# A change to a kernel

A Trainium2 kernel in raw Bass. Each change is traced through the code before it is run; then its result is given, and at the end why.

## The inputs

From the reference program:

~~~python
D_MODEL = 2048
BATCH = 1
SEQ = 256
DEPTH = 2
MEM_LEN = 256
HEAD_DIM = 128
N_MIX_HEADS = 12
N_MEM_HEADS = 4
MIX_WIDTH = N_MIX_HEADS * HEAD_DIM
MEM_WIDTH = N_MEM_HEADS * HEAD_DIM
CAT_WIDTH = MIX_WIDTH + MEM_WIDTH
Q_LORA = 512
KV_LORA = 512
QK_NOPE = 128
QK_ROPE = 64
V_HEAD = HEAD_DIM
ROPE_THETA = 10000.0
Q_BLOCK = 128
MLA_MIX_IN = Q_LORA + KV_LORA + QK_ROPE
MLA_IN = MLA_MIX_IN + MEM_WIDTH
CONV_WIDTH = 4
CHUNK = 64
GDN_MIX_IN = 4 * MIX_WIDTH + 2 * N_MIX_HEADS
GDN_IN = GDN_MIX_IN + MEM_WIDTH
D_FF = 4 * D_MODEL
ALPHA = (2 * DEPTH) ** 0.25
BETA_INIT = (8 * DEPTH) ** -0.25
N_MLA = (DEPTH + 1) // 2
N_GDN = DEPTH // 2
LN_EPS = 1e-5
RMS_EPS = 1e-6
kernel_name = "hybrid_mla_gdn_deepnorm_memory"
_drawn_inputs = setup_inputs
def setup_inputs(seed: int = 0) -> dict:
    key = jax.random.key(seed)
    ks = jax.random.split(key, 24)
    f32 = jnp.float32
    nrm = lambda k, shape, scale: jax.random.normal(k, shape, f32) * scale
    gain = lambda k, shape: 1.0 + 0.02 * jax.random.normal(k, shape, f32)
    offset = jax.random.randint(ks[2], (BATCH, 1), 0, 1024, dtype=jnp.int32)
    positions = (offset + jnp.arange(SEQ, dtype=jnp.int32)[None, :]).astype(jnp.int32)
    dt = jnp.exp(jax.random.uniform(ks[11], (N_GDN, N_MIX_HEADS), f32, np.log(1e-3), np.log(1e-1)))
    return {
        "x": jax.random.normal(ks[0], (BATCH, SEQ, D_MODEL), f32),
        "mem": jax.random.normal(ks[1], (BATCH, MEM_LEN, D_MODEL), f32),
        "positions": positions,
        "mla_w_in": nrm(ks[3], (N_MLA, D_MODEL, MLA_IN), D_MODEL ** -0.5),
        "mla_q_norm": gain(ks[4], (N_MLA, Q_LORA)),
        "mla_w_uq": nrm(ks[5], (N_MLA, Q_LORA, N_MIX_HEADS * (QK_NOPE + QK_ROPE)), Q_LORA ** -0.5),
        "mla_kv_norm": gain(ks[6], (N_MLA, KV_LORA)),
        "mla_w_ukv": nrm(ks[7], (N_MLA, KV_LORA, N_MIX_HEADS * (QK_NOPE + V_HEAD)), KV_LORA ** -0.5),
        "gdn_w_in": nrm(ks[8], (N_GDN, D_MODEL, GDN_IN), D_MODEL ** -0.5),
        "gdn_conv": nrm(ks[9], (N_GDN, CONV_WIDTH, 3 * MIX_WIDTH), CONV_WIDTH ** -0.5),
        "gdn_a_log": jnp.log(jax.random.uniform(ks[10], (N_GDN, N_MIX_HEADS), f32, 1.0, 16.0)),
        "gdn_dt_bias": dt + jnp.log(-jnp.expm1(-dt)),
        "gdn_o_norm": gain(ks[12], (N_GDN, HEAD_DIM)),
        "mem_w_kv": nrm(ks[13], (DEPTH, D_MODEL, 2 * MEM_WIDTH), D_MODEL ** -0.5),
        "w_out": nrm(ks[14], (DEPTH, CAT_WIDTH, D_MODEL), CAT_WIDTH ** -0.5 * BETA_INIT),
        "ln1_g": gain(ks[15], (DEPTH, D_MODEL)),
        "ln1_b": nrm(ks[16], (DEPTH, D_MODEL), 0.02),
        "mlp_w1": nrm(ks[17], (DEPTH, D_MODEL, D_FF), D_MODEL ** -0.5),
        "mlp_w2": nrm(ks[18], (DEPTH, D_FF, D_MODEL), D_FF ** -0.5 * BETA_INIT),
        "ln2_g": gain(ks[19], (DEPTH, D_MODEL)),
        "ln2_b": nrm(ks[20], (DEPTH, D_MODEL), 0.02),
    }
def setup_inputs(seed=0):
    import zlib
    import numpy as np
    out = dict(_drawn_inputs(seed))
    spreads = {}
    factors = {'mla_q_norm': 8.0,
     'mla_kv_norm': 8.0,
     'gdn_o_norm': 29.021,
     'mem': 3.629,
     'mem_w_kv': 3.543}
    for name, (base, spread) in spreads.items():
        noise = np.random.default_rng([zlib.crc32(name.encode()), seed]).standard_normal(out[name].shape)
        drawn = base * np.exp(spread * noise) if base else spread * noise
        out[name] = __import__('jax').numpy.asarray(drawn.astype(out[name].dtype))
    for name, factor in factors.items():
        out[name] = (out[name] * factor).astype(out[name].dtype)
    return out
~~~

## The kernel

This version passes the check below. Parts that the changes do not touch are left out, as marked.

~~~python
from contextlib import ExitStack
import numpy as np
import concourse.bass as bass
from concourse import mybir
F32 = mybir.dt.float32
F32R = mybir.dt.float32r
BF16 = mybir.dt.bfloat16
I32 = mybir.dt.int32
ACT = mybir.ActivationFunctionType
ALU = mybir.AluOpType
AX = mybir.AxisListType
P = 128
D = 2048
S = 256
TT = S // P
KT = D // P
NH = 12
# ... lines 18 to 20 left out
ROPE = 64
# ... lines 22 to 29 left out
NEG = -1e30
# ... lines 31 to 40 left out
GH = 4
HG = NH // GH
CHUNK = 64
# ... lines 44 to 46 left out
LEVELS = 6
# ... lines 48 to 61 left out
    at, n = {}, 0
    for name, k in stages:
        at[name] = n
# ... lines 65 to 89 left out
def place(nc):
# ... lines 91 to 93 left out
    def at(name, shape, dt, offset):
        size = int(np.prod(shape[1:])) * (2 if dt == BF16 else 4)
        assert offset + size <= end, name
        buffer = nc.alloc_sbuf_tensor_at(name, shape, dt, offset=offset)
        return buffer, offset + (size + 31) // 32 * 32
# ... lines 99 to 108 left out
    b.ident, o = at("ident", [P, P], F32, o)
    b.identb, o = at("identb", [P, P], BF16, o)
# ... lines 111 to 119 left out
    b.sums, o = at("sums", [P, 2, TT], F32, o)
    b.rinv, o = at("rinv", [P, 2, TT], F32, o)
    b.xf, o = at("xf", [P, 2, 2 * S], F32, o)
    b.km, o = at("km", [P, NM, S], F32, o)
    b.vm, o = at("vm", [P, TT, NM * P], F32, o)
    b.qm, o = at("qm", [P, NM, S], F32, o)
    stage = o
# ... lines 127 to 133 stand in the diff
    b.gcum, o = at("gcum", [P, TT, NH], F32, o)
    b.eg, o = at("eg", [P, TT, NH], F32, o)
    b.ek, o = at("ek", [P, TT, NH], F32, o)
    b.el, o = at("el", [P, NC, NH], F32, o)
    b.gt, o = at("gt", [P, 2, TT, NH], F32, o)
    b.arow, o = at("arow", [P, TT, 2 * NH], F32, o)
# ... lines 140 to 164 stand in the diff
    b.th, r = at("th", [P, GH, S], F32, h_region + KT * S * 4 + 12 * S * 4)
    b.ch, o = at("ch", [P, 8, S], F32R, stage)
    b.cl, o = at("cl", [P, 8, S], F32R, o)
    b.qn, o = at("qn", [P, NH, S], F32, o)
# ... lines 169 to 192 left out
    b.relu, o = at("relu", [P, 2, UP * S], F32, stage)
# ... lines 194 to 256 left out
        self.masks_set = signal("masks_set")
# ... lines 258 to 282 left out
        self.kd_set = signal("kd_set")
# ... lines 284 to 292 left out
        self.p_gb = signal("p_gb")
        self.d_diff = signal("d_diff")
        self.a_dec = signal("a_dec")
        self.p_l = signal("p_l")
        self.d_nt = signal("d_nt")
        self.p_aq = signal("p_aq")
        self.d_aq = signal("d_aq")
        self.bm_set = signal("bm_set")
        self.p_y = signal("p_y")
        self.a_y = signal("a_y")
        self.d_x = signal("d_x")
        self.d_xt = signal("d_xt")
        self.p_z = signal("p_z")
        self.p_zt = signal("p_zt")
        self.p_xt = signal("p_xt")
        self.p_w = signal("p_w")
        self.a_w = signal("a_w")
        self.p_u = signal("p_u")
# ... lines 311 to 332 left out
def build(nc, x, mem, positions_, mla_w_in, mla_q_norm, mla_w_uq, mla_kv_norm, mla_w_ukv, gdn_w_in, gdn_conv,
          gdn_a_log, gdn_dt_bias, gdn_o_norm, mem_w_kv, w_out, ln1_g, ln1_b, mlp_w1, mlp_w2, ln2_g, ln2_b, out):
    with ExitStack() as ctx:
        b = place(nc)
        sem = Semaphores(lambda name: ctx.enter_context(nc.semaphore(name)))
        quad_ps = [ctx.enter_context(nc.psum_tensor(f"quad{i}", [P, 4, 512], F32)) for i in range(2)]
        panel_ps = [quad_ps[i][:, 0:2, :] for i in range(2)]
        turn_ps = [quad_ps[0][:, 2 + i, :] for i in range(2)]
# ... lines 341 to 353 left out
        def _(sp):
# ... lines 355 to 375 left out
            def small_inputs():
# ... lines 377 to 384 left out
                sp.dma_start(b.alog[:, :], gdn_a_log.to_broadcast((P, NH))).then_inc(sem.gate_in, 16)
                sp.dma_start(b.dtb[:, :], gdn_dt_bias.to_broadcast((P, NH))).then_inc(sem.gate_in, 16)
                sp.dma_start(b.pos[:, :], positions_[0].rearrange("(t p) -> p t", p=P)).then_inc(sem.pos_in, 16)
            def gain_rows(g, o):
                sp.dma_start(b.gb[:, 0, :], g.to_broadcast((P, D))).then_inc(sem.gb_in, 16)
                sp.dma_start(b.gb[:, 1, :], o.to_broadcast((P, D))).then_inc(sem.gb_in, 16)
# ... lines 391 to 466 left out
        def _(pe):
            def panel_t(p, c0, chunks, ah, al, ready, off=0, poff=0, part=None):
# ... lines 469 to 472 left out
                for ci in range(first, after):
# ... lines 474 to 477 left out
                    for j in range(4):
                        o = ps[:, j // 2, (j % 2) * S:(j % 2 + 1) * S]
                        cols = slice(j * P, (j + 1) * P)
                        for k in range(CK):
# ... lines 482 to 484 left out
                            nc.tensor.matmul(o, b.whi[:, slot, k, cols], ah[:, kt, :], start=start, stop=False,
                                             skip_group_check=True)
                            nc.tensor.matmul(o, b.whi[:, slot, k, cols], al[:, kt, :], start=False, stop=False,
                                             skip_group_check=True)
# ... lines 489 to 542 left out
            def panel_short(p, c, ready):
# ... lines 544 to 547 left out
                for k in range(KT):
                    half = k % 2
# ... lines 550 to 556 left out
            def short_rows(src, then):
                for t in range(TT):
                    for half in range(2):
                        eye = b.ident[:, half * ROPE:(half + 1) * ROPE].unsqueeze(1).to_broadcast((P, 2, ROPE))
# ... lines 561 to 563 left out
                last.then_inc(then, 1)
# ... lines 565 to 638 left out
            def scores(n, causal, q, k, rope):
# ... lines 640 to 645 left out
                for t in range(TT):
# ... lines 647 to 650 left out
                    if rope:
                        half, pair = rope
# ... lines 653 to 665 left out
            def values(n, v):
# ... lines 667 to 669 left out
                blocks = key_blocks(n)
# ... lines 671 to 835 left out
            side_ps = [pt_ps, o_ps]
            def chunk_bank(j):
                return (side_ps[0], turn_ps[0], side_ps[1], side_ps[0])[j]
            def conv_turns(g, i):
                p = PANEL_AT[f"q{g}"] + i
                pe.wait_ge(sem.cv_set, 3 * g + i + 1)
                for t in range(TT):
                    for h in range(GH):
                        last = nc.tensor.transpose(panel_ps[p % 2][:, t, h * P:(h + 1) * P],
                                                   b.cv[:, h, t * P:(t + 1) * P], b.ident[:, :])
                last.then_inc(sem.cv_t, 1)
            def each(f, bank, then):
# ... lines 848 to 853 stand in the diff
                for i in range(i0, i0 + n):
                    if i < PANEL:
                        panel_r(PANEL_AT[f"z{g}"], CHUNK_AT[f"z{g}"], PANEL, b.xh, b.xl, after_turn("ln2_0"),
                                part=(i, i + 1))
# ... lines 858 to 860 left out
            def gdn(g):
# ... lines 862 to 864 left out
                for t in tiles:
# ... lines 866 to 870 left out
                    each(lambda h, o, s_: nc.tensor.transpose(o, b.kr[:, t, h, :], b.ident[:, :]), turn_ps[t], sem.p_kt)
                for t in tiles:
# ... lines 873 to 875 left out
                    each(lambda h, o, s_: nc.tensor.transpose(o, b.kb[:, t, h, :], b.ident[:, :]), side_ps[t], sem.p_kbt)
                beside(g, 2)
                for t in tiles:
                    pe.wait_ge(sem.a_kt, n0 + t + 1)
                    each(lambda h, o, s_: nc.tensor.transpose(o, b.qr[:, t, h, :], b.ident[:, :]), turn_ps[t], sem.p_qt)
# ... lines 881 to 892 stand in the diff
                    pe.wait_ge(sem.a_qt, n0 + t + 1)
                    each(lambda h, o, s_: nc.tensor.transpose(o, b.qr[:, t, h, :], b.ident[:, :]), turn_ps[t], sem.p_qdt)
                conv_turns(g, 2)
# ... lines 896 to 907 stand in the diff
                    for t in tiles:
# ... lines 909 to 925 stand in the diff
                    for t in tiles:
# ... lines 927 to 946 stand in the diff
                    t, c = j // 2, j % 2
                    r = slice(CHUNK * c, CHUNK * (c + 1))
                    ro = out_half(j)
                    m = g * NC + j
                    state = b.st[:, j % 2]
                    bank = chunk_bank(j)
                    if j:
# ... lines 954 to 958 left out
                        each(lambda h, o, s_: nc.tensor.matmul(o, b.wq[:, t, h, 2 * c:2 * c + 2, :].rearrange("p a i -> p (a i)"),
                                                               state[:, h, :], start=s_, stop=False, skip_group_check=True),
                             bank, sem.p_vn)
                        beside(g, 6 + LEVELS - 1 + j)
                    pe.wait_ge(sem.d_vn, m + 1)
                    if j < NC - 1:
                        each(lambda h, o, s_: nc.tensor.matmul(o, b.kr[r, t, h, :], b.vn[r, 0, h, :], start=s_, stop=True,
# ... lines 966 to 972 stand in the diff
                if g == HG - 1:
                    return
                turned_panel(f"k{g + 1}", 0, 4)
                turn_rows(g, turn_ps)
# ... lines 977 to 986 left out
            pe.wait_ge(sem.masks_set, 1)
            pe.wait_ge(sem.turn_f, TURN_AT["gdn0"])
            glog = b.glog[:, :, :].rearrange("p t h -> p (t h)")
            nc.tensor.matmul(turn_ps[0][:, 0:TT * NH], b.tri[:, :], glog, start=True, stop=True)
            nc.tensor.matmul(turn_ps[0][:, 32:32 + TT * NH], b.blk[:, :], glog, start=False, stop=True,
                             skip_group_check=True)
            for j in range(NC):
                c = CHUNK * (j % 2)
                last = nc.tensor.matmul(turn_ps[1][:, j * NH:(j + 1) * NH], b.blk[:, c:c + 1].to_broadcast((P, P)),
                                        b.glog[:, j // 2, :], start=j == 0, stop=True, skip_group_check=True)
# ... lines 997 to 1016 left out
        def _(act):
            def split(c, off=0):
# ... lines 1019 to 1023 left out
                nc.scalar.activation(b.whi[:, c % NSPLIT], b.raw[:, slot], ACT.Copy).then_inc(sem.hi_ready, 1)
            fed = [0]
            def feed(k):
                for _ in range(k):
                    if fed[0] < CHUNKS:
                        split(fed[0])
                        fed[0] += 1
# ... lines 1031 to 1036 left out
            def split_turn(g, dst, kt):
                act.wait_ge(sem.turn_f, g + 1)
                nc.scalar.activation(dst[:, kt:kt + 2, :].rearrange("p k s -> p (k s)"), b.xf[:, g % 2, :],
                                     ACT.Copy).then_inc(sem.turn_hi, 1)
# ... lines 1041 to 1087 left out
            nc.scalar.activation(b.kcol[:, :, :].rearrange("p a s -> p (a s)"), banks("kr")[:, 0, :], ACT.Copy).then_inc(sem.panel_free, 1)
            act.wait_ge(sem.kr_t, 1)
            nc.scalar.activation(b.krow[:, :, :, :].rearrange("p t a c -> p (t a c)"), pt_ps[:, 0:S],
                                 ACT.Copy).then_inc(sem.kr_rows, 1)
# ... lines 1092 to 1118 left out
            def rotated_out(g):
                act.wait_ge(sem.rot_t, g + 2)
                nc.scalar.activation(b.qrt[:, 2 * g:2 * g + 2, :].rearrange("p k s -> p (k s)"), pt_ps[:, :],
                                     ACT.Copy).then_inc(sem.rot_out, 1)
# ... lines 1123 to 1130 left out
            def probs_out(n):
# ... lines 1132 to 1135 left out
                nc.scalar.activation(b.probt[:, n % 2, 0:width], pt_ps[:, 0:width], ACT.Copy).then_inc(sem.pt_out, 1)
            def head_hi(n):
                act.wait_ge(sem.o_done, n + 1)
                nc.scalar.activation(b.hh[:, head_tile(n % KT), :], o_ps[:, 0:S], ACT.Copy).then_inc(sem.o_hi, 1)
# ... lines 1140 to 1174 left out
            def mlp_group(l, name, g, last_group=False, after_split=None):
                c0, off = CHUNK_AT[name], g * GCH
                for u in range(2 * UP):
# ... lines 1178 to 1188 left out
                    nc.scalar.activation(b.low[:, :, :], quad_ps[(PANEL_AT[name] + u) % 2][:, :, S:2 * S],
                                         ACT.Copy).then_inc(sem.low_out, 1)
                    split(c0 + NSPLIT + u * PANEL + PANEL - 1, off)
                    act.wait_ge(sem.sq_done, g * UP + (m + 1))
                    nc.scalar.activation(b.hh[:, 4 * u:4 * u + 4, :].rearrange("p k s -> p (k s)"),
                                         b.relu[:, u % 2, :], ACT.Copy).then_inc(sem.hid_hi, 1)
# ... lines 1195 to 1225 left out
            nc.scalar.activation(b.abcol[:, :, :].rearrange("p a s -> p (a s)"), banks("ab")[:, 0, :], ACT.Copy).then_inc(sem.panel_free, 1)
            act.wait_ge(sem.ab_t, 1)
            nc.scalar.activation(b.arow[:, :, :], pt_ps[:, 0:S].rearrange("p (t c) -> p t c", t=TT)[:, :, 0:2 * NH],
                                 ACT.Copy).then_inc(sem.ab_rows, 1)
# ... lines 1230 to 1272 left out
            def z_rows(g):
                panel_end(f"z{g}")
                act.wait_ge(sem.cv_set, 3 * g + 3)
                zr = b.zr[:, :, :, :].rearrange("p t h c -> p t (h c)")
# ... lines 1277 to 1280 left out
                nc.scalar.activation(b.th[:, :, :].rearrange("p h s -> p (h s)"),
                                     b.zr[:, :, :, :].rearrange("p t h c -> p (t h c)"), ACT.Tanh).then_inc(sem.z_tanh, 1)
            def bank_out(dst, t, ps, then, scale=1.0):
                nc.scalar.activation(dst[:, t].rearrange("p h c -> p (h c)"), ps[t][:, :], ACT.Copy,
                                     scale=scale).then_inc(then, 1)
            side_ps = [pt_ps, o_ps]
            def chunk_bank(j):
                return (side_ps[0], turn_ps[0], side_ps[1], side_ps[0])[j]
            def gdn(g):
                n0 = g * TT
                def keys_out():
                    feed(2)
                    for t in range(TT):
                        act.wait_ge(sem.p_kt, n0 + t + 1)
                        bank_out(b.kt, t, turn_ps, sem.a_kt)
                    for t in range(TT):
                        act.wait_ge(sem.p_kbt, n0 + t + 1)
                        bank_out(b.kbt, t, side_ps, sem.a_kbt)
                conv(g, 2, keys_out)
                feed(1)
                for t in range(TT):
                    act.wait_ge(sem.p_qt, n0 + t + 1)
                    bank_out(b.qt, t, turn_ps, sem.a_qt)
# ... lines 1304 to 1307 left out
                for t in range(TT):
                    act.wait_ge(sem.p_qdt, n0 + t + 1)
                    nc.scalar.activation(b.wq[:, t, :, 1:3, :], turn_ps[t][:, :].rearrange("p (h c i) -> p h c i", h=GH, c=2),
                                         ACT.Copy).then_inc(sem.a_qdt, 1)
                rows_out(g, 2)
                feed(2)
                for l in range(LEVELS):
# ... lines 1315 to 1321 stand in the diff
                    nc.scalar.activation(b.wq[:, t, :, 0:4:3, :], turn_ps[t][:, :].rearrange("p (h c i) -> p h c i", h=GH, c=2),
                                         ACT.Copy, scale=-1.0).then_inc(sem.a_w, 1)
                z_rows(g)
                for j in range(NC):
                    if j:
                        feed(1)
                    r = slice(CHUNK * (j % 2), CHUNK * (j % 2 + 1))
                    act.wait_ge(sem.p_o, g * NC + j + 1)
                    nc.scalar.activation(b.orow[r, j // 2].rearrange("p h c -> p (h c)"), chunk_bank(j)[out_half(j), :],
                                         ACT.Copy).then_inc(sem.a_o, 1)
# ... lines 1332 to 1336 left out
                for k in range(2):
                    split_turn(TURN_AT[f"gdn{g}"] + k, b.hh, g * GH + 2 * k)
# ... lines 1339 to 1355 left out
            def rows_hi(i):
                if i == 3:
                    for k in range(2):
                        split_turn(TURN_AT[f"gdn{HG - 1}"] + k, b.hh, (HG - 1) * GH + 2 * k)
# ... lines 1360 to 1364 left out
        def _(dve):
            steps = [0]
            def link(ins):
                steps[0] += 1
                ins.then_inc(sem.dve_step, 1)
                dve.wait_ge(sem.dve_step, steps[0])
# ... lines 1371 to 1375 left out
            def feed(k):
                for _ in range(k):
                    if fed[0] < CHUNKS:
                        split(fed[0])
                        fed[0] += 1
# ... lines 1381 to 1453 left out
            def row_norm(i, name, row):
                dve.wait_ge(sem.panel_free, PANEL_AT[name] + 1)
                link(nc.vector.tensor_tensor(b.csq[:, :, :], row[:, :, :], row[:, :, :], ALU.mult))
                nc.vector.tensor_reduce(b.css[:, i, :], b.csq[:, :, :], AX.X, ALU.add).then_inc(sem.c_sum, 1)
# ... lines 1458 to 1501 left out
            def add(name, u, t, c, first):
# ... lines 1503 to 1525 left out
            def last_rows(name, u, halves, g=0, first=True):
# ... lines 1527 to 1536 left out
                nc.vector.tensor_scalar(b.rs[:, :], b.mv[:, :, 1], LN_EPS, None, ALU.add).then_inc(sem.ln_mv, 1)
            def gained(t, c):
                return nc.vector.tensor_tensor(b.z[:, t, c], b.z[:, t, c], b.gb[:, 0, c], ALU.mult)
            def final_rows(name, u, halves, g):
# ... lines 1541 to 1546 left out
                def sums(t):
                    link(rows(1, t))
                    link(nc.vector.bn_aggr(b.mv[:, t, :], b.stats[:, t, :, :].rearrange("p a c -> p (a c)")))
                    nc.vector.tensor_scalar(b.rs[:, t:t + 1], b.mv[:, t, 1:2], LN_EPS, None, ALU.add).then_inc(sem.ln_mv, 1)
# ... lines 1551 to 1559 left out
                def scaled(t, j, add_):
                    c = slice(j * CN, (j + 1) * CN)
                    nc.vector.scalar_tensor_tensor(out=b.z[:, t, c], in0=b.z[:, t, c], scalar=b.rs[:, t:t + 1], in1=add_,
                                                   op0=ALU.mult, op1=ALU.add).then_inc(sem.fin, 1)
# ... lines 1564 to 1649 left out
            def mlp_group(l, name, g, first=False, stats=False, last_group=False, after_split=None):
                c0, off = CHUNK_AT[name], g * GCH
                for u in range(2 * UP):
# ... lines 1653 to 1665 left out
                    if u < UP:
# ... lines 1667 to 1669 left out
                        s_ = b.relu[:, u % 2, :]
                        nc.vector.tensor_tensor(s_.rearrange("p (k s) -> p k s", s=S),
                                                quad_ps[(PANEL_AT[name] + u) % 2][:, :, 0:S], b.low[:, :, :],
                                                ALU.add).then_inc(sem.panel_free, 1)
# ... lines 1674 to 1734 left out
            nc.vector.tensor_scalar(b.glog[:, :, :], g0, -1.0, None, ALU.mult).then_inc(sem.gates_set, 1)
            feed(3)
            dve.wait_ge(sem.p_gc, 1)
            gcum = b.gcum[:, :, :].rearrange("p t h -> p (t h)")
# ... lines 1739 to 1741 left out
            nc.vector.tensor_copy(b.el[:, :, :].rearrange("p j h -> p (j h)"),
                                  turn_ps[1][:, 0:NC * NH]).then_inc(sem.gcum_set, 1)
            def conv(g, i, splits=0, between=lambda: None):
# ... lines 1745 to 1747 left out
                for j in range(TAPS - 1):
                    shift = TAPS - 1 - j
                    for h in range(GH):
                        blk = i * NH + g * GH + h
# ... lines 1752 to 1761 left out
                nc.vector.scalar_tensor_tensor(out=b.cv[:, :, :].rearrange("p h s -> p (h s)"),
                                               in0=b.th[:, :, :].rearrange("p h s -> p (h s)"), scalar=1.0,
                                               in1=b.cv[:, :, :].rearrange("p h s -> p (h s)"), op0=ALU.add,
                                               op1=ALU.mult).then_inc(sem.cv_set, 1)
            def flat(x_):
                return x_[:, :, :, :].rearrange("p t h c -> p (t h c)")
            def heads(x_):
                return x_[:, :, :, :].rearrange("p t h c -> p (t h) c")
            def per_head(x_, g):
                return x_[:, :, g * GH:(g + 1) * GH].unsqueeze(3).to_broadcast((P, TT, GH, P))
            def factor(i):
                return b.ss[:, i, :].rearrange("p (t h) -> p t h", t=TT).unsqueeze(3).to_broadcast((P, TT, GH, P))
            side_ps = [pt_ps, o_ps]
            def chunk_bank(j):
                return (side_ps[0], turn_ps[0], side_ps[1], side_ps[0])[j]
            def times(out_, x_, y_):
                return nc.vector.tensor_tensor(out_, x_, y_, ALU.mult)
            def unit_rows(g):
                feed(1)
                dve.wait_ge(sem.g_rs, g + 1)
                link(times(b.kr[:, :, :, :], b.kr[:, :, :, :], factor(1)))
                times(b.qr[:, :, :, :], b.qr[:, :, :, :], factor(0)).then_inc(sem.kn_set, 1)
                times(b.kb[:, :, :, :], b.kr[:, :, :, :], per_head(b.beta, g)).then_inc(sem.kb_set, 1)
            def gdn(g):
                n0 = g * TT
                feed(1)
                for t in range(TT):
                    dve.wait_ge(sem.p_qt, n0 + t + 1)
# ... lines 1790 to 1797 stand in the diff
                times(b.vr[:, :, :, :], b.vr[:, :, :, :], per_head(b.beta, g))
                feed(1)
# ... lines 1800 to 1814 stand in the diff
                times(b.kb[:, :, :, :], b.kb[:, :, :, :], per_head(b.eg, g))
                for t in range(TT):
                    dve.wait_ge(sem.a_y, g * LEVELS * TT + t + 1)
                    nc.vector.tensor_tensor(b.xi[:, t], b.ys[:, t], eye, ALU.add).then_inc(sem.d_x, 1)
                feed(1)
                times(b.kr[:, :, :, :], b.kr[:, :, :, :], per_head(b.ek, g)).then_inc(sem.kd_set, 1)
                feed(1)
                for l in range(1, LEVELS):
                    if l > 1:
# ... lines 1824 to 1840 stand in the diff
                for t in range(TT):
                    dve.wait_ge(sem.p_u, n0 + t + 1)
                    nc.vector.tensor_copy(b.uu[:, t].rearrange("p h c -> p (h c)"), side_ps[t][:, :]).then_inc(sem.d_u, 1)
                for j in range(NC):
                    t = j // 2
                    r = slice(CHUNK * (j % 2), CHUNK * (j % 2 + 1))
                    vn = b.vn[r, 0].rearrange("p h c -> p (h c)")
                    uu = b.uu[r, t].rearrange("p h c -> p (h c)")
                    if j:
# ... lines 1850 to 1852 left out
                        nc.vector.tensor_tensor(vn, chunk_bank(j)[r, :], uu, ALU.add).then_inc(sem.d_vn, 1)
                    if j == NC - 1:
                        break
                    if j == 2:
                        dve.wait_ge(sem.z_tanh, g + 1)
                        nc.vector.scalar_tensor_tensor(out=flat(b.zr), in0=b.th[:, :, :].rearrange("p h s -> p (h s)"),
                                                       scalar=1.0, in1=flat(b.zr), op0=ALU.add, op1=ALU.mult)
                    dve.wait_ge(sem.p_ds, g * (NC - 1) + j + 1)
                    nxt = b.st[:, (j + 1) % 2].rearrange("p h c -> p (h c)")
                    if j == 0:
                        nc.vector.tensor_copy(nxt, turn_ps[1][:, :]).then_inc(sem.d_s, 1)
                    else:
                        dve.wait_ge(sem.pool_s, g * (NC - 2) + j)
                        nc.vector.tensor_tensor(nxt, turn_ps[1][:, :], b.st[:, 2].rearrange("p h c -> p (h c)"),
                                                ALU.add).then_inc(sem.d_s, 1)
# ... lines 1868 to 1870 left out
                link(times(flat(b.nt), flat(b.orow), flat(b.orow)))
                nc.vector.tensor_reduce(b.ss[:, 2, :], heads(b.nt), AX.X, ALU.add).then_inc(sem.o_ss, 1)
                link(times(flat(b.orow), flat(b.orow), flat(b.zr)))
                feed(1)
                def scaled():
                    dve.wait_ge(sem.o_rs, g + 1)
                    times(b.orow[:, :, :, :], b.orow[:, :, :, :], factor(2)).then_inc(sem.or_set, 1)
# ... lines 1878 to 1922 left out
        def _(pool):
            steps = [0]
            def link(ins):
                steps[0] += 1
                ins.then_inc(sem.pool_step, 1)
                pool.wait_ge(sem.pool_step, steps[0])
# ... lines 1929 to 1958 left out
            def rotate(x1, x2, t, n, o1, o2):
# ... lines 1960 to 1966 left out
                return nc.gpsimd.tensor_tensor(o2, tmp[2], tmp[3], ALU.add)
# ... lines 1968 to 1986 left out
            link(nc.gpsimd.memset(b.ones[:, :], 1.0))
            link(nc.gpsimd.tensor_copy(b.tri[:, :], b.ident[:, :]))
            for l in range(LEVELS):
                same(b.blk[:, :], 2 << l)
                m = b.level[:, l, :]
                link(nc.gpsimd.tensor_tensor(m, b.blk[:, :], b.tri[:, :], ALU.subtract))
                link(nc.gpsimd.affine_select(out=m, in_=m, compare_op=ALU.is_ge, fill=0.0, base=0, pattern=[[1, P]],
                                             channel_multiplier=-1))
# ... lines 1995 to 2001 stand in the diff
            def mlp(l):
                with pool.Fori(0, GROUPS) as g:
                    for u in range(UP):
                        pool.wait_ge(sem.hid_hi, g * UP + (UP * GROUPS * l + u + 1))
# ... lines 2006 to 2011 left out
            norm_rsqrt(1)
            def gdn(g):
                n0 = g * TT
# ... lines 2015 to 2022 stand in the diff
                           1.0, 1e-6, 2 * TT * GH))
                nc.gpsimd.tensor_scalar(b.ss[:, 0, :], b.ss[:, 0, :], float(P) ** -0.5, None, ALU.mult).then_inc(sem.g_rs, 1)
                for l in range(LEVELS):
                    for t in range(TT):
                        pool.wait_ge(sem.d_nt, n0 + t + 1)
                        if l:
                            pool.wait_ge(sem.p_y, (g * LEVELS + l - 1) * TT + t + 1)
                            if l == 1:
# ... lines 2031 to 2038 stand in the diff
                    nc.gpsimd.tensor_tensor(b.st[:, 2], b.st[:, j % 2],
                                            b.el[:, j, g * GH:(g + 1) * GH].unsqueeze(2).to_broadcast((P, GH, P)),
                                            ALU.mult).then_inc(sem.pool_s, 1)
                pool.wait_ge(sem.o_ss, g + 1)
                rsqrt(b.ss[:, 2, :], b.ss[:, 2, :], 1.0 / P, RMS_EPS, TT * GH).then_inc(sem.o_rs, 1)
                for k in range(2):
                    turn_lo(TURN_AT[f"gdn{g}"] + k, b.hh, b.hl, g * GH + 2 * k)
# ... lines 2046 to 2072 left out
~~~

## The check

Each version is built for the chip and then run in the instruction-level simulator with its race detector on. The run must end, and the outputs must be finite and agree with the reference within bounds. A version can fail by a data race, a semaphore race, a deadlock, NaN or inf, wrong values, a read of memory that it has not written, or a refusal by the build. The simulator fills memory that was never written with NaN and refuses most reads of bytes that still belong to an earlier tile.

## Change 1, to the kernel above

~~~diff
--- before.py
+++ after.py
@@ -127,7 +127,6 @@
     b.tri, o = at("tri", [P, P], F32, o)
     b.blk, o = at("blk", [P, P], F32, o)
     b.ones, o = at("ones", [P, P], F32, o)
-    b.negtri, o = at("negtri", [P, P], BF16, o)
     b.level, o = at("level", [P, LEVELS, P], F32, o)
     b.glog, o = at("glog", [P, TT, NH], F32, o)
     b.beta, o = at("beta", [P, TT, NH], F32, o)
@@ -140,25 +139,34 @@
     b.alog, o = at("alog", [P, NH], F32, o)
     b.dtb, o = at("dtb", [P, NH], F32, o)
     b.ss, o = at("ss", [P, 3, TT * GH], F32, o)
+    b.levelc, o = at("levelc", [P, LEVELS, CHUNK], F32, o)
+    b.tric, o = at("tric", [P, CHUNK], F32, o)
+    b.eyec, o = at("eyec", [P, CHUNK], F32, o)
+    b.negtric, o = at("negtric", [P, CHUNK], BF16, o)
     stage = o
     quad = [P, TT, GH, P]
+    half = [P, TT, GH, CHUNK]
+    b.bm, _ = at("bm", half, F32, stage)
     b.qr, o = at("qr", quad, F32, stage)
     b.kr, o = at("kr", quad, F32, o)
     b.vr, o = at("vr", quad, F32, o)
+    b.xi, _ = at("xi", half, F32, o)
     b.zr, o = at("zr", quad, F32, o)
     b.kb, o = at("kb", quad, F32, o)
+    b.xt, _ = at("xt", half, F32, o)
     b.kbt, o = at("kbt", quad, F32, o)
+    b.ys, _ = at("ys", half, F32, o)
     b.qt, o = at("qt", quad, F32, o)
     b.wq, o = at("wq", [P, TT, GH, 4, CHUNK], F32, o)
-    b.dt, o = at("dt", quad, F32, o)
+    b.dt, o = at("dt", half, F32, o)
+    b.tg, _ = at("tg", half, F32, o)
+    b.ntc, _ = at("ntc", half, F32, o)
     b.nt, o = at("nt", quad, F32, o)
     b.st, o = at("st", [P, 3, GH, P], F32, o)
-    b.bm = b.vn = b.qr
-    b.kt = b.xi = b.zr
-    b.xt = b.kbt
-    b.ys = b.uu = b.qt
+    b.vn = b.qr
+    b.kt = b.zr
+    b.uu = b.qt
     b.orow = b.kb
-    b.tg = b.nt
     b.aq = b.dt
     b.abcol, _ = at("abcol", [P, 2, S], F32, stage)
     b.cv, r = at("cv", [P, GH, S], F32, h_region + 12 * S * 4)
@@ -848,6 +856,12 @@
                 for h in range(GH):
                     last = f(h, bank[:, h * P:(h + 1) * P], h == 0)
                 last.then_inc(then, 1)
+            def blocks(f, bank, then):
+                for h in range(GH):
+                    for c in range(2):
+                        r = slice(CHUNK * c, CHUNK * (c + 1))
+                        last = f(h, r, bank[r, h * CHUNK:(h + 1) * CHUNK], h == 0)
+                last.then_inc(then, 1)
             def turned_panel(name, first, after):
                 panel_t(PANEL_AT[name], CHUNK_AT[name], PANEL, b.xh, b.xl, after_turn("ln2_0"), part=(first, after))
             def beside(g, i0, n=1):
@@ -881,12 +895,11 @@
                 for t in tiles:
                     pe.wait_ge(sem.tg_set, n0 + t + 1)
                     pe.wait_ge(sem.a_kbt, n0 + t + 1)
-                    nc.tensor.matmul(side_ps[t][:, :], b.ones[:, :], b.tg[:, t].rearrange("p h c -> p (h c)"),
+                    nc.tensor.matmul(side_ps[t][:, 0:GH * CHUNK], b.blk[:, :], b.tg[:, t].rearrange("p h c -> p (h c)"),
                                      start=True, stop=False, skip_group_check=True)
-                    for h in range(GH):
-                        last = nc.tensor.matmul(side_ps[t][:, h * P:(h + 1) * P], b.identb[:, :], b.negtri[:, :],
-                                                start=False, stop=h == GH - 1, skip_group_check=True)
-                    last.then_inc(sem.p_gb, 1)
+                    nc.tensor.matmul(side_ps[t][:, 0:GH * CHUNK].rearrange("p (h c) -> p h c", h=GH), b.identb[:, :],
+                                     b.negtric[:, :].unsqueeze(1).to_broadcast((P, GH, CHUNK)),
+                                     start=False, stop=True, skip_group_check=True).then_inc(sem.p_gb, 1)
                 beside(g, 3)
                 for t in tiles:
                     pe.wait_ge(sem.qd_set, g + 1)
@@ -896,12 +909,12 @@
                 beside(g, 4)
                 for t in tiles:
                     pe.wait_ge(sem.d_diff, n0 + t + 1)
-                    each(lambda h, o, s_: nc.tensor.matmul(o, b.kt[:, t, h, :], b.kbt[:, t, h, :], start=s_, stop=True,
-                                                           skip_group_check=True), side_ps[t], sem.p_l)
+                    blocks(lambda h, r, o, s_: nc.tensor.matmul(o, b.kt[:, t, h, r], b.kbt[:, t, h, r], start=s_, stop=True,
+                                                                skip_group_check=True), side_ps[t], sem.p_l)
                 for t in tiles:
                     pe.wait_ge(sem.a_qdt, n0 + t + 1)
-                    each(lambda h, o, s_: nc.tensor.matmul(o, b.kt[:, t, h, :], b.qt[:, t, h, :], start=s_, stop=True,
-                                                           skip_group_check=True), turn_ps[t], sem.p_aq)
+                    blocks(lambda h, r, o, s_: nc.tensor.matmul(o, b.kt[:, t, h, r], b.qt[:, t, h, r], start=s_, stop=True,
+                                                                skip_group_check=True), turn_ps[t], sem.p_aq)
                 beside(g, 5)
                 for l in range(LEVELS):
                     m0 = (g * LEVELS + l) * TT
@@ -909,17 +922,17 @@
                         pe.wait_ge(sem.bm_set, m0 + t + 1)
                         if l == 0:
                             pe.wait_ge(sem.d_aq, n0 + t + 1)
-                            each(lambda h, o, s_: nc.tensor.transpose(o, b.bm[:, t, h, :], b.ident[:, :]),
-                                 turn_ps[t], sem.p_y)
+                            blocks(lambda h, r, o, s_: nc.tensor.matmul(o, b.bm[r, t, h, :], b.ident[r, r], start=s_, stop=True, skip_group_check=True),
+                                   turn_ps[t], sem.p_y)
                         else:
                             pe.wait_ge(sem.d_x, (g * (LEVELS - 1) + l - 1) * TT + t + 1)
-                            each(lambda h, o, s_: nc.tensor.matmul(o, b.bm[:, t, h, :], b.xi[:, t, h, :], start=s_,
-                                                                   stop=True, skip_group_check=True),
-                                 turn_ps[t], sem.p_y)
+                            blocks(lambda h, r, o, s_: nc.tensor.matmul(o, b.bm[r, t, h, :], b.xi[r, t, h, :], start=s_,
+                                                                        stop=True, skip_group_check=True),
+                                   turn_ps[t], sem.p_y)
                     if l > 1:
                         for t in tiles:
-                            each(lambda h, o, s_: nc.tensor.transpose(o, b.xi[:, t, h, :], b.ident[:, :]),
-                                 side_ps[t], sem.p_xt)
+                            blocks(lambda h, r, o, s_: nc.tensor.matmul(o, b.xi[r, t, h, :], b.ident[r, r], start=s_, stop=True, skip_group_check=True),
+                                   side_ps[t], sem.p_xt)
                     beside(g, 6 + l)
                     if l == 0:
                         continue
@@ -927,20 +940,28 @@
                         pe.wait_ge(sem.a_y, m0 + t + 1)
                         pe.wait_ge(sem.d_xt, m0 - TT + t + 1)
                         if l < LEVELS - 1:
-                            each(lambda h, o, s_: nc.tensor.matmul(o, b.xt[:, t, h, :], b.ys[:, t, h, :], start=s_,
-                                                                   stop=True, skip_group_check=True),
-                                 turn_ps[t], sem.p_z)
+                            blocks(lambda h, r, o, s_: nc.tensor.matmul(o, b.xt[r, t, h, :], b.ys[r, t, h, :], start=s_,
+                                                                        stop=True, skip_group_check=True),
+                                   turn_ps[t], sem.p_z)
                         else:
-                            each(lambda h, o, s_: nc.tensor.matmul(o, b.ys[:, t, h, :], b.xt[:, t, h, :], start=s_,
-                                                                   stop=True, skip_group_check=True),
-                                 side_ps[t], sem.p_zt)
+                            blocks(lambda h, r, o, s_: nc.tensor.matmul(o, b.ys[r, t, h, :], b.xt[r, t, h, :], start=s_,
+                                                                        stop=True, skip_group_check=True),
+                                   side_ps[t], sem.p_zt)
                 for t in tiles:
                     pe.wait_ge(sem.d_xt, (g + 1) * LEVELS * TT - TT + t + 1)
                     pe.wait_ge(sem.kd_set, g + 1)
-                    each(lambda h, o, s_: nc.tensor.matmul(o, b.kb[:, t, h, :], b.xt[:, t, h, :], start=s_, stop=True,
-                                                           skip_group_check=True), turn_ps[t], sem.p_w)
-                    each(lambda h, o, s_: nc.tensor.matmul(o, b.xt[:, t, h, :], b.vr[:, t, h, :], start=s_, stop=True,
-                                                           skip_group_check=True), side_ps[t], sem.p_u)
+                    for h in range(GH):
+                        for c in range(2):
+                            r = slice(CHUNK * c, CHUNK * (c + 1))
+                            last = nc.tensor.matmul(turn_ps[t][:, h * P + c * CHUNK:h * P + (c + 1) * CHUNK], b.kb[r, t, h, :],
+                                                    b.xt[r, t, h, :], start=h == 0 and c == 0, stop=True, skip_group_check=True)
+                    last.then_inc(sem.p_w, 1)
+                    for h in range(GH):
+                        for c in range(2):
+                            r = slice(CHUNK * c, CHUNK * (c + 1))
+                            last = nc.tensor.matmul(side_ps[t][r, h * P:(h + 1) * P], b.xt[r, t, h, :], b.vr[r, t, h, :],
+                                                    start=h == 0, stop=True, skip_group_check=True)
+                    last.then_inc(sem.p_u, 1)
                 for t in tiles:
                     pe.wait_ge(sem.a_w, n0 + t + 1)
                 for j in range(NC):
@@ -966,7 +987,7 @@
                                                                skip_group_check=True), turn_ps[1], sem.p_ds)
                     if j == 0:
                         pe.wait_ge(sem.d_u, n0 + 1)
-                    each(lambda h, o, s_: nc.tensor.matmul(o[ro, :], b.aq[r, t, h, r], b.vn[r, 0, h, :],
+                    each(lambda h, o, s_: nc.tensor.matmul(o[ro, :], b.aq[r, t, h, :], b.vn[r, 0, h, :],
                                                            start=j == 0 and s_, stop=True, skip_group_check=True),
                          bank, sem.p_o)
                 beside(g, 6 + LEVELS - 1 + NC)
@@ -1315,7 +1336,8 @@
                     for t in range(TT):
                         m = (g * LEVELS + l) * TT + t
                         act.wait_ge(sem.p_y, m + 1)
-                        bank_out(b.ys, t, turn_ps, sem.a_y)
+                        nc.scalar.activation(b.ys[:, t].rearrange("p h c -> p (h c)"), turn_ps[t][:, 0:GH * CHUNK],
+                                             ACT.Copy).then_inc(sem.a_y, 1)
                     feed(1)
                 for t in range(TT):
                     act.wait_ge(sem.p_w, n0 + t + 1)
@@ -1790,8 +1812,8 @@
                 times(b.qr[:, :, :, :], b.qr[:, :, :, :], per_head(b.eg, g)).then_inc(sem.qd_set, 1)
                 for t in range(TT):
                     dve.wait_ge(sem.p_gb, n0 + t + 1)
-                    nc.vector.tensor_tensor(b.dt[:, t], side_ps[t][:, :].rearrange("p (h c) -> p h c", h=GH),
-                                            b.gcum[:, t, g * GH:(g + 1) * GH].unsqueeze(2).to_broadcast((P, GH, P)),
+                    nc.vector.tensor_tensor(b.dt[:, t], side_ps[t][:, 0:GH * CHUNK].rearrange("p (h c) -> p h c", h=GH),
+                                            b.gcum[:, t, g * GH:(g + 1) * GH].unsqueeze(2).to_broadcast((P, GH, CHUNK)),
                                             ALU.subtract).then_inc(sem.d_diff, 1)
                 feed(1)
                 dve.wait_ge(sem.panel_free, PANEL_AT[f"v{g}"] + 1)
@@ -1800,15 +1822,15 @@
                 for t in range(TT):
                     dve.wait_ge(sem.p_l, n0 + t + 1)
                     dve.wait_ge(sem.a_dec, n0 + t + 1)
-                    nc.vector.scalar_tensor_tensor(out=b.nt[:, t].rearrange("p h c -> p (h c)"), in0=side_ps[t][:, :],
+                    nc.vector.scalar_tensor_tensor(out=b.ntc[:, t].rearrange("p h c -> p (h c)"), in0=side_ps[t][:, 0:GH * CHUNK],
                                                    scalar=-1.0, in1=b.dt[:, t].rearrange("p h c -> p (h c)"),
                                                    op0=ALU.mult, op1=ALU.mult).then_inc(sem.d_nt, 1)
                 for t in range(TT):
                     dve.wait_ge(sem.p_aq, n0 + t + 1)
                     dve.wait_ge(sem.d_nt, n0 + t + 1)
-                    times(b.aq[:, t].rearrange("p h c -> p (h c)"), turn_ps[t][:, :],
+                    times(b.aq[:, t].rearrange("p h c -> p (h c)"), turn_ps[t][:, 0:GH * CHUNK],
                           b.dt[:, t].rearrange("p h c -> p (h c)")).then_inc(sem.d_aq, 1)
-                eye = b.ident[:, :].unsqueeze(1).to_broadcast((P, GH, P))
+                eye = b.eyec[:, :].unsqueeze(1).to_broadcast((P, GH, CHUNK))
                 for t in range(TT):
                     dve.wait_ge(sem.bm_set, g * LEVELS * TT + t + 1)
                     nc.vector.tensor_tensor(b.xt[:, t], b.bm[:, t], eye, ALU.add).then_inc(sem.d_xt, 1)
@@ -1824,17 +1846,17 @@
                         for t in range(TT):
                             dve.wait_ge(sem.p_xt, (g * (LEVELS - 2) + l - 2) * TT + t + 1)
                             nc.vector.tensor_copy(b.xt[:, t].rearrange("p h c -> p (h c)"),
-                                                  side_ps[t][:, :]).then_inc(sem.d_xt, 1)
-                    feed(1)
+                                                  side_ps[t][:, 0:GH * CHUNK]).then_inc(sem.d_xt, 1)
                     for t in range(TT):
                         if l < LEVELS - 1:
                             dve.wait_ge(sem.p_z, (g * (LEVELS - 2) + l - 1) * TT + t + 1)
                             x_ = b.xi[:, t].rearrange("p h c -> p (h c)")
-                            nc.vector.tensor_tensor(x_, turn_ps[t][:, :], x_, ALU.add).then_inc(sem.d_x, 1)
+                            nc.vector.tensor_tensor(x_, turn_ps[t][:, 0:GH * CHUNK], x_, ALU.add).then_inc(sem.d_x, 1)
                         else:
                             dve.wait_ge(sem.p_zt, n0 + t + 1)
                             x_ = b.xt[:, t].rearrange("p h c -> p (h c)")
-                            nc.vector.tensor_tensor(x_, side_ps[t][:, :], x_, ALU.add).then_inc(sem.d_xt, 1)
+                            nc.vector.tensor_tensor(x_, side_ps[t][:, 0:GH * CHUNK], x_, ALU.add).then_inc(sem.d_xt, 1)
+                    feed(1)
                 dve.wait_ge(sem.p_u, n0 + 1)
                 nc.vector.tensor_copy(b.vn[0:CHUNK, 0].rearrange("p h c -> p (h c)"),
                                       side_ps[0][0:CHUNK, :]).then_inc(sem.d_vn, 1)
@@ -1995,7 +2017,12 @@
                 link(nc.gpsimd.tensor_copy(b.tri[:, :], b.blk[:, :]))
             link(nc.gpsimd.affine_select(out=b.tri[:, :], in_=b.tri[:, :], compare_op=ALU.is_ge, fill=0.0, base=0,
                                          pattern=[[1, P]], channel_multiplier=-1))
-            nc.gpsimd.tensor_scalar(b.negtri[:, :], b.tri[:, :], -NEG, NEG, ALU.mult, ALU.add).then_inc(sem.masks_set, 1)
+            for c in range(2):
+                r = slice(CHUNK * c, CHUNK * (c + 1))
+                nc.gpsimd.tensor_copy(b.levelc[r, :, :], b.level[r, :, r])
+                nc.gpsimd.tensor_copy(b.eyec[r, :], b.ident[r, r])
+                link(nc.gpsimd.tensor_copy(b.tric[r, :], b.tri[r, r]))
+            nc.gpsimd.tensor_scalar(b.negtric[:, :], b.tric[:, :], -NEG, NEG, ALU.mult, ALU.add).then_inc(sem.masks_set, 1)
             def norm_rsqrt(n):
                 pool.wait_ge(sem.ln_mv, n + 1)
                 nc.gpsimd.tensor_tensor(b.rs[:, :], b.rs[:, :], b.mhalf[:, 0:TT], ALU.pow).then_inc(sem.ln_rs, 1)
@@ -2015,8 +2042,8 @@
                 for t in range(TT):
                     if g:
                         pool.wait_ge(sem.or_set, g)
-                    nc.gpsimd.tensor_tensor(b.tg[:, t], b.tri[:, :].unsqueeze(1).to_broadcast((P, GH, P)),
-                                            b.glog[:, t, g * GH:(g + 1) * GH].unsqueeze(2).to_broadcast((P, GH, P)),
+                    nc.gpsimd.tensor_tensor(b.tg[:, t], b.tric[:, :].unsqueeze(1).to_broadcast((P, GH, CHUNK)),
+                                            b.glog[:, t, g * GH:(g + 1) * GH].unsqueeze(2).to_broadcast((P, GH, CHUNK)),
                                             ALU.mult).then_inc(sem.tg_set, 1)
                 pool.wait_ge(sem.g_ss, g + 1)
                 link(rsqrt(b.ss[:, 0:2, :].rearrange("p a h -> p (a h)"), b.ss[:, 0:2, :].rearrange("p a h -> p (a h)"),
@@ -2031,8 +2058,8 @@
                                 pool.wait_ge(sem.d_xt, g * LEVELS * TT + t + 1)
                         else:
                             pool.wait_ge(sem.p_qdt, n0 + t + 1)
-                        nc.gpsimd.tensor_tensor(b.bm[:, t], b.nt[:, t],
-                                                b.level[:, l, :].unsqueeze(1).to_broadcast((P, GH, P)),
+                        nc.gpsimd.tensor_tensor(b.bm[:, t], b.ntc[:, t],
+                                                b.levelc[:, l, :].unsqueeze(1).to_broadcast((P, GH, CHUNK)),
                                                 ALU.mult).then_inc(sem.bm_set, 1)
                 for j in range(1, NC - 1):
                     pool.wait_ge(sem.d_s, g * (NC - 1) + j)
~~~

### Trace

1. The hunks in order.
   - Placement: `negtri` goes. `levelc`, `tric`, `eyec`, `negtric` are added. `bm`, `xi`, `xt`, `ys`, `tg`, `ntc` become half-size overlays; `dt` halves.
   - PE: helper `blocks`, writing `bank[r, h*64:(h+1)*64]`.
   - PE: `p_gb` uses `blk` and a broadcast `negtric`, 256 columns.
   - PE: `p_l`, `p_aq`, `p_y`, `p_xt`, `p_z`, `p_zt` go by 64×64 block; `p_w` and `p_u` contract 64 rows at a time.
   - PE: `p_o` reads `aq[r, t, h, :]`.
   - ACT: `a_y` copies 256 columns.
   - DVE: `d_diff`, `d_nt`, `d_aq`, `d_x`, `d_xt` narrow to 256; `eye` comes from `eyec`; `feed(1)` moves behind the level's `p_z` work.
   - Pool: builds the compact masks; `tg` and `bm` use them.

2. Space. `levelc` is 6·64·4 = 1536 bytes, `tric` and `eyec` 256 each, `negtric` 128, less 256 for `negtri`: the second `stage` moves up 1920 bytes. `dt` then falls from 4096 to 2048, so the gdn region ends 128 bytes lower. Other tenants of `stage` (`ch`, `relu`) move up 1920; their total needs left-out lines, and the growth is small. All sizes are multiples of 32.

3. Do the overlays now clobber the other tile's data? A `quad` tile is 4096 bytes and a half tile 2048, so both `t` of a half tile lie in `t = 0` of the old one.
   - `bm[:, 0]` and `bm[:, 1]` lie in `qr[:, 0]`. Pool waits `p_qdt` at n0+1 before writing `bm[:, 0]`; that increment follows all transposes of `qr[:, 0]`. `bm[:, 1]` waits n0+2.
   - `xi` lies in `kt[:, 0]`. DVE has waited both `p_aq` counts in the `d_aq` loop, and those matmuls follow the `p_l` ones, before its first `d_x`.
   - `xt` lies in `kbt[:, 0]`; both `p_l` waits precede the first `d_xt`.
   - `ys` lies in `qt[:, 0]`. ACT writes it after `p_y`, issued after both `p_aq` groups. The Trainium skill's TensorE page states that matmuls start and end in program order.
   None is written while its old tenant is still needed.

4. The tails of those overlays. `uu[:, 0]` covers both halves of `ys`; DVE writes it after `p_u` n0+1, and both `p_zt` groups come earlier on PE. `vn[0:64, 0]` covers `bm`; the last `bm` reads are the level-5 `p_y`, also earlier. `zr` covers `xi`; ACT has waited both `p_w` before `z_rows`. `tg` and `ntc` coincide per `t`: `ntc` follows `p_l`, which follows `d_diff`, which follows the `p_gb` read of `tg`. In the next group `tg` waits `or_set`, after `nt` was consumed.

5. Mask construction. `levelc[r] = level[r, :, r]`, `eyec[r] = ident[r, r]`, `tric[r] = tri[r, r]` keep their partitions, 0:64 and 64:128. Is `negtric` fed by an unfinished `tric`? Each trip's `tric` copy is linked, so both halves are complete. The unlinked copies precede that link on the same queue, and each Pool core takes its instructions in order. DVE reads `eyec` only after `bm_set`, far behind `masks_set`. Writers exist for all new names.

6. `p_gb`. `blk` marks equal 64-blocks, so row m receives the sum over its own chunk of `tric[k, c]·g[k]`, the chunk's cumulative gate at column c. Before, `ones` could sum everything because `tri` was block diagonal; with compressed columns `blk` is the needed matrix. `negtric` adds 0 where c ≥ m and -1e30 elsewhere. Output 4·64 = 256 columns fits one bank; the moving operand repeats by a zero step. The `a_dec` line is left out.

7. Start flags in `blocks`. For h=0, c=0 `start` clears quadrants 0 and 1; for h=0, c=1 it clears 2 and 3. h=1 to 3 then write columns 64:256 with bits clear and overwrite. Every byte of `[:, 0:256]` is written before ACT or DVE reads it. Operands: at c=1, `bm[64:128]` and `ident[64:128, 64:128]` start at the same partition. The product is `bm` transposed, block by block.

8. Level products. `p_y`, `p_z`, `p_zt` and `p_u` are products of block-diagonal matrices, so per-block contraction over r is equivalent. `p_w` writes d rows 0:128 into columns h·128 + c·64, which matches the `(h c i)` view in `a_w`. Its sole start, h=0 and c=0, spans all four quadrants. For j=3, `aq[64:128, 1, h, :]` is the same block formerly at `[r, r]`. Values agree.

9. Does `p_w` collide in PSUM? Successive matmuls use row tiles 0:64 and 64:128, and both write partitions 0:128 of `turn_ps[t]`, at columns such as 0:64 and 64:128. The Trainium skill's PSUM page warns that different row tiles writing one bank and quadrant together collide, disjoint columns included. No semaphore separates them. Against that, they sit on one queue, touch disjoint bytes and complete in program order; no byte of one is another's. Whether the simulator models concurrent row tiles is not settled by the printed lines. `blocks` calls with operands at `r` also change row tile, but write different quadrants. This stays the open risk.

10. The moved `feed(1)`. At l=1, DVE formerly split before waiting `p_z`; now after. PE runs `beside(g, 6 + l)` before `p_z`, so could PE need that very split? Printed feeds ahead of l=1 are `unit_rows` 1, entry 1, after `d_diff` 1, after `vr` 1, and two around `kd_set`: six, besides earlier work by `conv` and the other panels. The total number of feeds is unchanged, at a lag of one. How far splitting leads consumption depends on left-out lines; nothing printed shows a lead of zero. No cycle can be established.

11. Semaphore counts. `blocks` increments once per call as `each` did. `p_gb`, `p_w`, `p_u` increment once per t. `p_xt` at l=2 gives g·8+1 and 2, as DVE waits. Pool's next-level `bm` write still waits the matching `p_y`, and at l=1 also `d_xt`. Unchanged.

12. Weighing. The arithmetic, overlays and counts close. The riskiest new access is `p_w`, two row tiles into all quadrants of one bank; PE's program order and disjoint columns close it as a byte race, though not as a physical collision. The moved feed is second. The forecast is a pass, with a bank conflict as the main alternative.

Verdict before the run: it passes the check (chance of passing: 66 in 100).

### Result

The version failed with a data race.

~~~text
PsumBankConflict: PSUM bank conflict (core 0): PE WRITE(quad0) and the earlier PE WRITE(quad0) both use PSUM bank 2, partitions 0-31, and nothing orders them: the earlier instruction is PE instruction #6892 and engine PE is only synchronized with PE instructions through #6883. PSUM collision: two Tensor Engine matmuls from different row tiles (stationary operands at SBUF partitions 0 and 64, tiling mode 64x128) write the same PSUM bank quadrant (partitions 0-127 and 0-127) without ordering. The PE array runs different row tiles of one tiling mode concurrently; on trn2 this is NRT error 1004 (PSUM_COLLISION) at 4 or more fp32 columns per matmul and silently wrong sums at 1-2 columns.
Prior Instruction I-9051 :  PE Matmult wait:S[kd_set]>=1 out=[dt.float32@quad0_set+1024:[[2048, 128], [1, 64]]] in=[dt.float32@xt_99_set:[[512, 64], [1, 64]], dt.float32@kb_98_set:[[1024, 64], [1, 128]]] start_tensor_calc=True stop_tensor_calc=True tile_size=(64, 128) tile_position=(0, 0) 
Current Instruction I-9052 :  PE Matmult out=[dt.float32@quad0_set+1088:[[2048, 128], [1, 64]]] in=[dt.float32@xt_99_set+32768:[[512, 64], [1, 64]], dt.float32@kb_98_set+65536:[[1024, 64], [1, 128]]] start_tensor_calc=False stop_tensor_calc=True tile_size=(64, 128) tile_position=(64, 0) 
~~~

## Trying a fix

Step 9 found it: `p_w` matmuls I-9051 and I-9052 read row tiles 0 and 64 and write `quad0` bank 2, all quadrants, at +1024 and +1088. PE is synchronized only through #6883. Each change of row tile needs a completion wait.

~~~diff
--- before.py
+++ after.py
@@ -315,4 +315,5 @@
         self.p_xt = signal("p_xt")
         self.p_w = signal("p_w")
+        self.p_wr = signal("p_wr")
         self.a_w = signal("a_w")
         self.p_u = signal("p_u")
@@ -951,9 +952,12 @@
                     pe.wait_ge(sem.d_xt, (g + 1) * LEVELS * TT - TT + t + 1)
                     pe.wait_ge(sem.kd_set, g + 1)
-                    for h in range(GH):
-                        for c in range(2):
-                            r = slice(CHUNK * c, CHUNK * (c + 1))
+                    for c in range(2):
+                        r = slice(CHUNK * c, CHUNK * (c + 1))
+                        for h in range(GH):
                             last = nc.tensor.matmul(turn_ps[t][:, h * P + c * CHUNK:h * P + (c + 1) * CHUNK], b.kb[r, t, h, :],
                                                     b.xt[r, t, h, :], start=h == 0 and c == 0, stop=True, skip_group_check=True)
+                        if c == 0:
+                            last.then_inc(sem.p_wr, 1)
+                            pe.wait_ge(sem.p_wr, n0 + t + 1)
                     last.then_inc(sem.p_w, 1)
                     for h in range(GH):
~~~

All four matmuls of row tile 0 complete before row tile 64 writes the bank. The one start still precedes every other write, so each column is overwritten once. `p_wr` reaches `n0 + t + 1` once per tile and no other engine uses it; `p_w` keeps its counts. The `blocks` products and `p_u` tie each row tile to its own quadrants. The added semaphore and a later fault hidden so far, such as the moved `feed(1)`, remain the risks, and look small. Chance of passing: 83 in 100.

The patched version passed the check.

The run confirms that `p_wr` orders the two row tiles of `p_w`; the patched version was not run on a chip. It cures the fault and gives up their overlap. "Each change of row tile needs a completion wait" is too wide: `p_u` changes row tile with no wait, in separate quadrants. Nor do all `blocks` products "tie each row tile to its own quadrants": `p_l` and `p_aq` contract all 128 partitions.

## Why change 1 failed

The rule that decides the case is on the Trainium skill's PSUM page: matmuls from different row tiles may not write one bank and quadrant at the same time, whichever columns they write.

Before the change, `p_w` read `b.kb[:, t, h, :]`, all 128 rows, so it had a single row tile.

A chip would be harmed: the page reports error 1004 on trn2 for such writes at four or more fp32 columns, and here there are 64.

The trace in hindsight. Step 9 reached the exact place, gave the rule and left it as the open risk, but set against it: "they sit on one queue, touch disjoint bytes and complete in program order". Completion order does not keep two matmuls from overlapping. The TensorE page cited in step 3 has matmuls on different row groups running concurrently, about 4 ns apart, while still ending in order.

Step 12 then closed it "as a byte race", which was not the risk, and forecast a pass while leaving the physical collision open.

Step 9 was right on the `blocks` calls with operands at `r`: their two row tiles write different quadrants, and the patched version keeps them. The moved `feed(1)` of step 10, named as second risk, also stands in the patched version and causes no deadlock there. The byte sums of step 2 recount correctly. Step 8 counts `p_u` among the products of block-diagonal matrices; only its `b.xt` operand is block-diagonal and `b.vr` is not, but that is enough for the split over `r`.

To carry over. When a matmul's contraction is split into row blocks, list each piece's row tile from its operands' start partition, and check that pieces of one tiling mode with different row tiles, and with neither a wait that covers the earlier piece nor an explicit drain between them, never write the same PSUM bank and quadrant, even at disjoint columns on one queue.
